# Rescheduling of the last retention chunk, the conformer gating on the Vector engine, and the weight splitting in the stick-breaking mixer

A Trainium2 kernel in raw Bass, reviewed for correctness before it was run.

## The reference

~~~python
import math
import jax, jax.numpy as jnp
from jax import lax
import numpy as np
D_MODEL = 1024
BATCH = 1
SEQ = 256
DEPTH = 4
CHUNK = 64
N_MIXERS = 3
N_RET = (DEPTH + 2) // 3
N_CONV = (DEPTH + 1) // 3
N_SB = DEPTH // 3
RET_HEADS = 4
RET_DK = D_MODEL // RET_HEADS
RET_DV = 2 * D_MODEL // RET_HEADS
ROPE_BASE = 10000.0
CONV_WIDTH = 31
SB_HEADS = 16
SB_DH = D_MODEL // SB_HEADS
SB_BLOCK = 128
D_FF = 4 * D_MODEL
EPS = 1e-6
def rms_norm(x, w):
    xf = x.astype(jnp.float32)
    y = xf * lax.rsqrt(jnp.mean(xf * xf, axis=-1, keepdims=True) + EPS)
    return (y * w.astype(jnp.float32)).astype(x.dtype)
def layer_norm(x, w, b):
    xf = x.astype(jnp.float32)
    mu = jnp.mean(xf, axis=-1, keepdims=True)
    var = jnp.mean(jnp.square(xf - mu), axis=-1, keepdims=True)
    y = (xf - mu) * lax.rsqrt(var + EPS)
    return y * w.astype(jnp.float32) + b.astype(jnp.float32)
def apply_rotary(t, seq_len):
    half = t.shape[-1] // 2
    inv_freq = ROPE_BASE ** (-jnp.arange(half, dtype=jnp.float32) / half)
    ang = jnp.arange(seq_len, dtype=jnp.float32)[:, None] * inv_freq[None, :]
    cos = jnp.cos(ang)[:, None, :]
    sin = jnp.sin(ang)[:, None, :]
    t1, t2 = t[..., :half], t[..., half:]
    return jnp.concatenate([t1 * cos - t2 * sin, t1 * sin + t2 * cos], axis=-1)
def retention_chunkwise(q, k, v):
    b, s, h, _ = q.shape
    n = s // CHUNK
    def to_chunks(t):
        return t.reshape(b, n, CHUNK, h, -1).transpose(1, 0, 3, 2, 4)
    log_g = jnp.log(1.0 - jnp.exp2(-5.0 - jnp.arange(h, dtype=jnp.float32)))
    idx = jnp.arange(CHUNK, dtype=jnp.float32)
    intra_decay = jnp.exp(log_g[:, None, None] * jnp.abs(idx[:, None] - idx[None, :]))
    q_decay = jnp.exp(log_g[:, None] * (idx + 1.0))[..., None]
    k_decay = jnp.exp(log_g[:, None] * (CHUNK - 1.0 - idx))[..., None]
    chunk_decay = jnp.exp(log_g * CHUNK)[:, None, None]
    def step(state, inp):
        qc, kc, vc = inp
        scores = jnp.einsum('bhcd,bhsd->bhcs', qc, kc) * intra_decay
        out = (jnp.einsum('bhcs,bhse->bhce', scores, vc)
               + jnp.einsum('bhcd,bhde->bhce', qc * q_decay, state))
        state = state * chunk_decay + jnp.einsum('bhsd,bhse->bhde', kc * k_decay, vc)
        return state, out
    state0 = jnp.zeros((b, h, q.shape[-1], v.shape[-1]), jnp.float32)
    _, out = lax.scan(step, state0, (to_chunks(q), to_chunks(k), to_chunks(v)))
    return out.transpose(1, 0, 3, 2, 4).reshape(b, s, h, -1)
def retention_mixer(xn, w_in, q_gain, k_gain, gn_w, gn_b, w_out):
    b, s, _ = xn.shape
    proj = xn @ w_in
    q, k, v, g = jnp.split(proj, [D_MODEL, 2 * D_MODEL, 4 * D_MODEL], axis=-1)
    q = rms_norm(q.reshape(b, s, RET_HEADS, RET_DK), q_gain).astype(jnp.float32)
    k = rms_norm(k.reshape(b, s, RET_HEADS, RET_DK), k_gain).astype(jnp.float32)
    v = v.reshape(b, s, RET_HEADS, RET_DV).astype(jnp.float32)
    q = apply_rotary(q, s)
    k = apply_rotary(k, s) * (RET_DK ** -0.5)
    y = retention_chunkwise(q, k, v)
    mu = jnp.mean(y, axis=-1, keepdims=True)
    var = jnp.mean(jnp.square(y - mu), axis=-1, keepdims=True)
    y = (y - mu) * lax.rsqrt(var + EPS)
    y = y * gn_w.astype(jnp.float32).reshape(RET_HEADS, RET_DV) + gn_b.astype(jnp.float32).reshape(RET_HEADS, RET_DV)
    y = y.reshape(b, s, 2 * D_MODEL).astype(xn.dtype)
    return (jax.nn.silu(g) * y) @ w_out
def conformer_conv_mixer(xn, pw1_w, pw1_b, dw_w, dw_b, ln_w, ln_b, pw2_w, pw2_b):
    h = xn @ pw1_w + pw1_b
    a, gate = jnp.split(h, 2, axis=-1)
    h = a * jax.nn.sigmoid(gate)
    h = lax.conv_general_dilated(
        h, dw_w[:, None, :].astype(h.dtype), window_strides=(1,),
        padding=[(CONV_WIDTH - 1, 0)],
        dimension_numbers=('NWC', 'WIO', 'NWC'),
        feature_group_count=D_MODEL) + dw_b
    h = layer_norm(h, ln_w, ln_b)
    h = jax.nn.silu(h).astype(xn.dtype)
    return h @ pw2_w + pw2_b
def stick_breaking_mixer(xn, w_in, q_gain, k_gain, w_out):
    b, s, _ = xn.shape
    proj = xn @ w_in
    q, k, v = jnp.split(proj, 3, axis=-1)
    q = rms_norm(q.reshape(b, s, SB_HEADS, SB_DH), q_gain).astype(jnp.float32).transpose(0, 2, 1, 3)
    k = rms_norm(k.reshape(b, s, SB_HEADS, SB_DH), k_gain).astype(jnp.float32).transpose(0, 2, 1, 3)
    v = v.reshape(b, s, SB_HEADS, SB_DH).astype(jnp.float32).transpose(0, 2, 1, 3)
    scale = SB_DH ** -0.5
    outs = []
    for b0 in range(0, s, SB_BLOCK):
        kend = b0 + SB_BLOCK
        z = jnp.einsum('bhqd,bhkd->bhqk', q[:, :, b0:kend], k[:, :, :kend]) * scale
        t_idx = b0 + jnp.arange(SB_BLOCK)
        s_idx = jnp.arange(kend)
        mask = s_idx[None, :] < t_idx[:, None]
        log_1mb = jnp.where(mask, jax.nn.log_sigmoid(-z), 0.0)
        log_w = jax.nn.log_sigmoid(z) + lax.cumsum(log_1mb, axis=3, reverse=True) - log_1mb
        a = jnp.where(mask, jnp.exp(log_w), 0.0)
        outs.append(jnp.einsum('bhqk,bhkd->bhqd', a, v[:, :, :kend]))
    y = jnp.concatenate(outs, axis=2).transpose(0, 2, 1, 3).reshape(b, s, D_MODEL).astype(xn.dtype)
    return y @ w_out
def squared_relu_mlp(xn, w1, w2):
    h = jax.nn.relu(xn @ w1)
    return (h * h) @ w2
def first_inputs(seed: int = 0) -> dict:
    key = jax.random.key(seed)
    ks = iter(jax.random.split(key, 32))
    f32 = jnp.float32
    def nrm(shape, scale):
        return jax.random.normal(next(ks), shape, f32) * scale
    def gain(shape):
        return 1.0 + 0.02 * jax.random.normal(next(ks), shape, f32)
    D = D_MODEL
    return {
        "x": jax.random.normal(next(ks), (BATCH, SEQ, D), f32),
        "norm_mix": gain((DEPTH, D)),
        "norm_ffn": gain((DEPTH, D)),
        "ret_w_in": nrm((N_RET, D, 6 * D), D ** -0.5),
        "ret_q_norm": gain((N_RET, RET_DK)),
        "ret_k_norm": gain((N_RET, RET_DK)),
        "ret_gn_w": gain((N_RET, 2 * D)),
        "ret_gn_b": nrm((N_RET, 2 * D), 0.01),
        "ret_w_out": nrm((N_RET, 2 * D, D), (2 * D) ** -0.5),
        "conv_pw1_w": nrm((N_CONV, D, 2 * D), D ** -0.5),
        "conv_pw1_b": nrm((N_CONV, 2 * D), 0.01),
        "conv_dw_w": nrm((N_CONV, CONV_WIDTH, D), CONV_WIDTH ** -0.5),
        "conv_dw_b": nrm((N_CONV, D), 0.01),
        "conv_ln_w": gain((N_CONV, D)),
        "conv_ln_b": nrm((N_CONV, D), 0.01),
        "conv_pw2_w": nrm((N_CONV, D, D), D ** -0.5),
        "conv_pw2_b": nrm((N_CONV, D), 0.01),
        "sb_w_in": nrm((N_SB, D, 3 * D), D ** -0.5),
        "sb_q_norm": gain((N_SB, SB_DH)),
        "sb_k_norm": gain((N_SB, SB_DH)),
        "sb_w_out": nrm((N_SB, D, D), D ** -0.5),
        "ffn_w1": nrm((DEPTH, D, D_FF), D ** -0.5),
        "ffn_w2": nrm((DEPTH, D_FF, D), D_FF ** -0.5),
        "final_norm": gain((D,)),
    }
def first_block(x, norm_mix, norm_ffn,
              ret_w_in, ret_q_norm, ret_k_norm, ret_gn_w, ret_gn_b, ret_w_out,
              conv_pw1_w, conv_pw1_b, conv_dw_w, conv_dw_b, conv_ln_w, conv_ln_b, conv_pw2_w, conv_pw2_b,
              sb_w_in, sb_q_norm, sb_k_norm, sb_w_out,
              ffn_w1, ffn_w2, final_norm):
    for i in range(DEPTH):
        kind = i % N_MIXERS
        j = i // N_MIXERS
        h = rms_norm(x, norm_mix[i])
        if kind == 0:
            m = retention_mixer(h, ret_w_in[j], ret_q_norm[j], ret_k_norm[j],
                                ret_gn_w[j], ret_gn_b[j], ret_w_out[j])
        elif kind == 1:
            m = conformer_conv_mixer(h, conv_pw1_w[j], conv_pw1_b[j], conv_dw_w[j], conv_dw_b[j],
                                     conv_ln_w[j], conv_ln_b[j], conv_pw2_w[j], conv_pw2_b[j])
        else:
            m = stick_breaking_mixer(h, sb_w_in[j], sb_q_norm[j], sb_k_norm[j], sb_w_out[j])
        x = x + m
        x = x + squared_relu_mlp(rms_norm(x, norm_ffn[i]), ffn_w1[i], ffn_w2[i])
    return rms_norm(x, final_norm)
DEPTH_2 = 2
CONV_WIDTH_2 = D_MODEL
CONV_K = 3
POOL_WIDTH = D_MODEL
POOL_GROUPS = 4
POOL_WINDOWS = (2, 4, 8, 16)
N_HEADS = 16
N_KV_HEADS = 4
HEAD_DIM = D_MODEL // N_HEADS
WINDOW = 128
BLOCK = 128
N_BUCKETS = 32
MAX_DISTANCE = 128
N_BRANCHES = 3
D_FF_2 = -(-8 * D_MODEL // (3 * 256)) * 256
NEG_INF = -1e30
Q_WIDTH = N_HEADS * HEAD_DIM
KV_WIDTH = N_KV_HEADS * HEAD_DIM
IN_SIZES = (CONV_WIDTH_2, CONV_WIDTH_2, CONV_WIDTH_2, POOL_WIDTH, Q_WIDTH, KV_WIDTH, KV_WIDTH,
            D_MODEL, D_MODEL, D_MODEL)
IN_TOTAL = sum(IN_SIZES)
def rms_norm_2(x, g):
    xf = x.astype(jnp.float32)
    y = xf * lax.rsqrt(jnp.mean(xf * xf, axis=-1, keepdims=True) + EPS)
    return (y * g.astype(jnp.float32)).astype(x.dtype)
def split_points():
    pts, acc = [], 0
    for s in IN_SIZES[:-1]:
        acc += s
        pts.append(acc)
    return pts
def t5_bucket(rel):
    half = N_BUCKETS // 2
    max_exact = half // 2
    ret = jnp.where(rel > 0, half, 0)
    n = jnp.abs(rel)
    nf = jnp.maximum(n, 1).astype(jnp.float32)
    large = max_exact + (jnp.log(nf / max_exact) / math.log(MAX_DISTANCE / max_exact)
                         * (half - max_exact)).astype(jnp.int32)
    large = jnp.minimum(large, half - 1)
    return ret + jnp.where(n < max_exact, n, large)
def short_conv_mixer(b_gate, c_gate, xin, conv_w, w_out):
    u = c_gate * xin
    y = lax.conv_general_dilated(u, conv_w, window_strides=(1,),
                                 padding=[(CONV_K // 2, CONV_K // 2)],
                                 dimension_numbers=("NWC", "WIO", "NWC"),
                                 feature_group_count=u.shape[-1])
    return (b_gate * y) @ w_out
def multiscale_pool_mixer(u, w_pool, pool_scale):
    B, S, W = u.shape
    cg = W // POOL_GROUPS
    uf = u.astype(jnp.float32).reshape(B, S, POOL_GROUPS, cg)
    cs = jnp.pad(jnp.cumsum(uf, axis=1), ((0, 0), (1, 0), (0, 0), (0, 0)))
    t = jnp.arange(S)
    outs = []
    for gi, w in enumerate(POOL_WINDOWS):
        lo = jnp.maximum(t - w // 2, 0)
        hi = jnp.minimum(t + (w - 1 - w // 2), S - 1)
        csg = cs[:, :, gi]
        s = jnp.take(csg, hi + 1, axis=1) - jnp.take(csg, lo, axis=1)
        cnt = (hi - lo + 1).astype(jnp.float32)[None, :, None]
        outs.append(s / cnt - uf[:, :, gi])
    p = jnp.stack(outs, axis=2).astype(u.dtype)
    y = jnp.einsum("bsgc,gcd->bsgd", p, w_pool).reshape(B, S, W)
    return y * pool_scale
def windowed_gqa(q, k, v, rel_bias, sink):
    B, S, _ = q.shape
    nb = S // BLOCK
    G = N_HEADS // N_KV_HEADS
    qb = q.reshape(B, nb, BLOCK, N_KV_HEADS, G, HEAD_DIM)
    pad = ((0, 0), (BLOCK, BLOCK), (0, 0))
    kp = jnp.pad(k, pad).reshape(B, nb + 2, BLOCK, N_KV_HEADS, HEAD_DIM)
    vp = jnp.pad(v, pad).reshape(B, nb + 2, BLOCK, N_KV_HEADS, HEAD_DIM)
    kb = jnp.concatenate([kp[:, :-2], kp[:, 1:-1], kp[:, 2:]], axis=2)
    vb = jnp.concatenate([vp[:, :-2], vp[:, 1:-1], vp[:, 2:]], axis=2)
    scores = jnp.einsum("bnqhgd,bnkhd->bhgnqk", qb, kb,
                        preferred_element_type=jnp.float32) * (HEAD_DIM ** -0.5)
    qi = jnp.arange(BLOCK)[:, None]
    kj = jnp.arange(3 * BLOCK)[None, :]
    rel = kj - BLOCK - qi
    bias = rel_bias[t5_bucket(rel)].astype(jnp.float32)
    bias = jnp.transpose(bias, (2, 0, 1)).reshape(N_KV_HEADS, G, 1, BLOCK, 3 * BLOCK)
    kabs = jnp.arange(nb)[:, None, None] * BLOCK + kj[None] - BLOCK
    valid = (jnp.abs(rel)[None] <= WINDOW) & (kabs >= 0) & (kabs < S)
    scores = jnp.where(valid, scores + bias, NEG_INF)
    sink_l = sink.astype(jnp.float32).reshape(N_KV_HEADS, G, 1, 1, 1)
    m = jnp.maximum(jnp.max(scores, axis=-1, keepdims=True), sink_l)
    p = jnp.exp(scores - m)
    denom = jnp.sum(p, axis=-1, keepdims=True) + jnp.exp(sink_l - m)
    p = (p / denom).astype(v.dtype)
    out = jnp.einsum("bhgnqk,bnkhd->bnqhgd", p, vb)
    return out.reshape(B, S, N_HEADS * HEAD_DIM)
def hybrid_layer(x, w_in, conv_w, w_a_out, w_pool, pool_scale, w_attn_out, sink, w_o,
                 g_mix, g_ffn, w_gu, w_down, rel_bias):
    h = rms_norm_2(x, g_mix)
    proj = h @ w_in
    b_a, c_a, x_a, u_p, q, k, v, ga, gp, gt = jnp.split(proj, split_points(), axis=-1)
    y_a = short_conv_mixer(b_a, c_a, x_a, conv_w, w_a_out)
    y_p = multiscale_pool_mixer(u_p, w_pool, pool_scale)
    y_t = windowed_gqa(q, k, v, rel_bias, sink) @ w_attn_out
    merged = jax.nn.sigmoid(ga) * y_a + jax.nn.sigmoid(gp) * y_p + jax.nn.sigmoid(gt) * y_t
    x = x + merged @ w_o
    h2 = rms_norm_2(x, g_ffn)
    gate, up = jnp.split(h2 @ w_gu, [D_FF_2], axis=-1)
    return x + (jax.nn.silu(gate) * up) @ w_down
def second_inputs(seed: int = 0) -> dict:
    key = jax.random.key(seed)
    ks = jax.random.split(key, 16)
    nrm = lambda k, shape, scale: jax.random.normal(k, shape, jnp.float32) * scale
    cg = POOL_WIDTH // POOL_GROUPS
    return {
        "x": nrm(ks[0], (BATCH, SEQ, D_MODEL), 1.0),
        "w_in": nrm(ks[1], (DEPTH_2, D_MODEL, IN_TOTAL), D_MODEL ** -0.5),
        "conv_w": nrm(ks[2], (DEPTH_2, CONV_K, 1, CONV_WIDTH_2), CONV_K ** -0.5),
        "w_a_out": nrm(ks[3], (DEPTH_2, CONV_WIDTH_2, D_MODEL), CONV_WIDTH_2 ** -0.5),
        "w_pool": nrm(ks[4], (DEPTH_2, POOL_GROUPS, cg, cg), cg ** -0.5),
        "pool_scale": 1.0 + nrm(ks[5], (DEPTH_2, POOL_WIDTH), 0.02),
        "w_attn_out": nrm(ks[6], (DEPTH_2, Q_WIDTH, D_MODEL), Q_WIDTH ** -0.5),
        "attn_sink": nrm(ks[7], (DEPTH_2, N_HEADS), 0.5),
        "w_o": nrm(ks[8], (DEPTH_2, D_MODEL, D_MODEL), D_MODEL ** -0.5),
        "g_mix": 1.0 + nrm(ks[9], (DEPTH_2, D_MODEL), 0.02),
        "g_ffn": 1.0 + nrm(ks[10], (DEPTH_2, D_MODEL), 0.02),
        "w_gu": nrm(ks[11], (DEPTH_2, D_MODEL, 2 * D_FF_2), D_MODEL ** -0.5),
        "w_down": nrm(ks[12], (DEPTH_2, D_FF_2, D_MODEL), D_FF_2 ** -0.5),
        "rel_bias": nrm(ks[13], (N_BUCKETS, N_HEADS), 0.5),
        "g_final": 1.0 + nrm(ks[14], (D_MODEL,), 0.02),
    }
def second_block(x, w_in, conv_w, w_a_out, w_pool, pool_scale, w_attn_out, attn_sink, w_o,
              g_mix, g_ffn, w_gu, w_down, rel_bias, g_final):
    for layer in range(DEPTH_2):
        x = hybrid_layer(x, w_in[layer], conv_w[layer], w_a_out[layer], w_pool[layer],
                         pool_scale[layer], w_attn_out[layer], attn_sink[layer], w_o[layer],
                         g_mix[layer], g_ffn[layer], w_gu[layer], w_down[layer], rel_bias)
    return rms_norm_2(x, g_final)
def setup_inputs(seed=0):
    out = dict(first_inputs(seed))
    for name, value in second_inputs(seed + 1).items():
        if name != "x":
            out[name + "_2"] = value
    return out
def reference(
    x, norm_mix, norm_ffn, ret_w_in, ret_q_norm, ret_k_norm, ret_gn_w, ret_gn_b, ret_w_out,
    conv_pw1_w, conv_pw1_b, conv_dw_w, conv_dw_b, conv_ln_w, conv_ln_b, conv_pw2_w, conv_pw2_b,
    sb_w_in, sb_q_norm, sb_k_norm, sb_w_out, ffn_w1, ffn_w2, final_norm, w_in_2, conv_w_2,
    w_a_out_2, w_pool_2, pool_scale_2, w_attn_out_2, attn_sink_2, w_o_2, g_mix_2, g_ffn_2,
    w_gu_2, w_down_2, rel_bias_2, g_final_2,
):
    x = first_block(
        x, norm_mix, norm_ffn, ret_w_in, ret_q_norm, ret_k_norm, ret_gn_w, ret_gn_b, ret_w_out,
        conv_pw1_w, conv_pw1_b, conv_dw_w, conv_dw_b, conv_ln_w, conv_ln_b, conv_pw2_w,
        conv_pw2_b, sb_w_in, sb_q_norm, sb_k_norm, sb_w_out, ffn_w1, ffn_w2, final_norm,
    )
    return second_block(
        x, w_in_2, conv_w_2, w_a_out_2, w_pool_2, pool_scale_2, w_attn_out_2, attn_sink_2,
        w_o_2, g_mix_2, g_ffn_2, w_gu_2, w_down_2, rel_bias_2, g_final_2,
    )
_drawn_inputs = setup_inputs
def setup_inputs(seed=0):
    import zlib
    import numpy as np
    out = dict(_drawn_inputs(seed))
    spreads = {}
    factors = {'ret_gn_b': 4.958,
     'conv_pw1_b': 7.506,
     'conv_dw_b': 3.756,
     'conv_ln_w': 3.452,
     'conv_ln_b': 7.954,
     'conv_pw2_b': 4.692,
     'sb_q_norm': 8.0,
     'sb_k_norm': 8.0,
     'pool_scale_2': 5.308,
     'attn_sink_2': 8.0,
     'g_ffn_2': 3.052,
     'g_final_2': 8.071,
     'rel_bias_2': 3.796}
    for name, (base, spread) in spreads.items():
        noise = np.random.default_rng([zlib.crc32(name.encode()), seed]).standard_normal(out[name].shape)
        drawn = base * np.exp(spread * noise) if base else spread * noise
        out[name] = __import__('jax').numpy.asarray(drawn.astype(out[name].dtype))
    for name, factor in factors.items():
        out[name] = (out[name] * factor).astype(out[name].dtype)
    return out
~~~

## The kernel before

This version passed the check below.

Parts that the change does not touch are left out, as marked.

~~~python
import numpy as np
import concourse.bass as bass
from concourse import mybir
F32 = mybir.dt.float32
F32R = mybir.dt.float32r
ALU = mybir.AluOpType
ACT = mybir.ActivationFunctionType
AX = mybir.AxisListType
P = 128
D = 1024
SEQ = 256
KT = D // P
UNIT = 4096
EPS = 1e-6
NEG = -1e30
RET_HEADS, RET_DK, RET_DV, CHUNK = 4, 256, 512, 64
SB_HEADS, SB_DH = 16, 64
TAPS = 31
D_FF2 = 2816
N_HEADS, N_KV, HEAD_DIM, WINDOW = 16, 4, 64, 128
POOL_WINDOWS = (2, 4, 8, 16)
FFN1_CHUNKS = 8
FFN2_CHUNKS = D_FF2 // 256
HYBRID_UNITS = 24
# ... lines 25 to 75 left out
def lay_out_weights(a):
# ... lines 77 to 79 left out
    def rows_on_partitions(w):
        k, n = w.shape
        return w.reshape(k // P, P, n).transpose(1, 0, 2).reshape(P, -1)
    def cols(w, first, second=None):
        second = first + 256 if second is None else second
        unit(rows_on_partitions(w[:, first:first + 256]), rows_on_partitions(w[:, second:second + 256]))
    def tokens(w, first, second=None):
        second = first + 256 if second is None else second
        w = np.concatenate([w[:, first:first + 256], w[:, second:second + 256]], axis=1)
# ... lines 89 to 226 left out
def build_program(nc, stream, columns, x_in, rows, tables, rel_bias, scratch, out):
# ... lines 228 to 233 left out
    with ctx:
        def sb(name, shape, dt=F32):
            return ctx.enter_context(nc.sbuf_tensor(name, shape, dt))
        def sem(name):
            return ctx.enter_context(nc.semaphore(name))
# ... lines 239 to 261 left out
        acc = ctx.enter_context(nc.psum_tensor("acc", [P, 2, D], F32))
        pair = [ctx.enter_context(nc.psum_tensor(f"pair{i}", [P, 1024], F32)) for i in range(2)]
# ... lines 264 to 313 left out
        def colv(name, i, n=1):
            return cols[:, col_at[name] + i:col_at[name] + i + n]
        def four(s):
            return slice(4 * s, 4 * s + 4)
        def tiles(ap, t=SEQ):
            return ap.rearrange("p (k t) -> p k t", t=t)
        R_Q, R_K = tiles(work[:, 0:2048]), tiles(work[:, 2048:4096])
        R_DECAY = work[:, 4096:5632].rearrange("p (h t) -> p h t", h=RET_HEADS)
        R_COS, R_SIN = (work[:, a:a + 256].rearrange("p (a d) -> p a d", a=2) for a in (5632, 5888))
        R_GAIN = work[:, 6144:6656].rearrange("p (g d) -> p g d", g=2)
        R_V = work[:, 10240:12288].rearrange("p (b a d) -> p b a d", b=2, a=2)
        R_SG = work[:, 8192:10240].rearrange("p (b a d) -> p b a d", b=2, a=2)
        R_S = work[:, 7680:8064]
        R_GN = work[:, 12288:13312].rearrange("p (g d) -> p g d", g=2)
        R_N = work[:, 13312:14336].rearrange("p (a d) -> p a d", a=2)
        R_T = work[:, 14336:15360].rearrange("p (a d) -> p a d", a=2)
        R_ROT = work[:, 6656:7680].rearrange("p (a d) -> p a d", a=2)
        UW = SEQ + TAPS - 1
        C_U = tiles(work[:, 0:KT * UW], UW)
        C_Y, C_SQ = tiles(work[:, 2304:4352]), tiles(work[:, 0:2048])
        C_MEAN = work[:, 6400:6528]
        C_M = work[:, 6528:6784]
        C_B = work[:, 6784:7808]
        C_PE_TILES = (3, 5, 7)
        C_SPACE = [(work, 10240, 48), (work, 4352, 16), (work, 7808, 19),
                   (val[:].rearrange("p b n -> p (b n)"), 0, 10)]
        C_DIAG = [region[:, a + P * i:a + P * (i + 1)] for region, a, n in C_SPACE for i in range(n)]
        S_QA, S_QB, S_K = (tiles(work[:, a:a + 2048]) for a in (0, 2048, 4096))
        S_V = work[:, 6144:8192].rearrange("p (a d) -> p a d", a=2)
        S_MASK, S_BOUND = work[:, 14336:14720], work[:, 14720:15104]
        S_TRI, S_ONES = work[:, 15104:15232], work[:, 15232:15360]
        S_GAIN = work[:, 15360:15488].rearrange("p (g d) -> p g d", g=2)
        S_Z, S_L = (work[:, a:a + 3072].rearrange("p (b h t) -> p b h t", b=4, h=2) for a in (8192, 11264))
        H_MERGED = work[:, 0:2048].rearrange("p (i n) -> p i n", i=2)
        H_SIG = work[:, 2048:4096].rearrange("p (i n) -> p i n", i=2)
        H_U = tiles(work[:, 4096:6160], SEQ + 2)
        H_CV = tiles(work[:, 6160:8208])
        H_UP = work[:, 8208:10256].rearrange("p (a d) -> p a d", a=2)
        H_POOL = work[:, 10256:12304].rearrange("p (g a t) -> p g a t", g=4, a=2)
        H_QA, H_QB = tiles(work[:, 4096:6144]), tiles(work[:, 6144:8192])
        H_S = [work[:, a:a + 1024].rearrange("p (g t) -> p g t", t=SEQ) for a in (8208, 9232, 15360)]
        H_PT = work[:, 10256:12304].rearrange("p (b h a t) -> p b h a t", b=2, h=2, a=2)
        H_K = tiles(work[:, 12304:12816])
        H_V = work[:, 12816:13328].rearrange("p (a d) -> p a d", a=2)
        H_BIAS = work[:, 13328:14864].rearrange("p (b h r) -> p b h r", b=2, h=2)
        H_SINK = work[:, 14864:14896].rearrange("p (j g) -> p j g", g=4)
        ROW = work[:, 15360:16384]
        B_HOT, B_REL, B_VEC = work[:, 15360:15872], work[:, 8064:8192], work[:, 15872:16384]
        TABLES_BIAS, TABLES_RET, TABLES_CONV, TABLES_SB, TABLES_HYBRID = 6, (6, 16), 7, 12, (18, 20)
        ATTN_OUT = [n_units - 2 * FFN2_CHUNKS * (2 - layer) - HYBRID_UNITS * (1 - layer) - 4 for layer in range(2)]
        CONV_FIRST = 16 + 2 * FFN1_CHUNKS
        ZEROED_CONV, ZEROED_SB, ZEROED_EDGES, ZEROED_Q = 4, 7, (9, 13), (11, 15)
        @block.sync
        def _(sp):
            S = Place()
# ... lines 369 to 410 left out
        def _(pool):
            S = Place()
# ... lines 413 to 416 left out
            def zero(ap, value=0.0):
                pool.memset(ap, value).then_inc(zeroed, 1)
                pool.wait_ge(zeroed, S.due("zeroed"))
            def region_free():
                pool.wait_ge(released, S.due("released"))
# ... lines 422 to 511 left out
        def _(pe):
            S = Place()
# ... lines 514 to 533 left out
            def await_chunks(n):
                S.c += n
                pe.wait_ge(act_lo_done, S.at(S.c, "c"))
            def three(o, a_hi, a_lo, b_hi, b_lo, start, stop):
                mm(o, a_hi, b_hi, start=start, stop=False)
                mm(o, a_hi, b_lo, start=False, stop=False)
                return mm(o, a_lo, b_hi, start=False, stop=stop)
            def unit_f(a_hi=act_hi, a_lo=act_lo, middle=None):
                o = open_pair()
                for piece in range(2):
# ... lines 544 to 644 left out
            def retention(with_bias):
                uses = []
                for i in range(4):
                    if i == 0:
                        first_unit("T")
                    else:
                        if i == 3 and with_bias:
                            pe.wait_ge(table, 16 * TABLES_BIAS)
                            pe.wait_ge(zeroed, 2)
                            mm(acc[:, 0, 0:512], B_REL, B_HOT, start=True, stop=True).then_inc(bias_product, 1)
                        unit_t()
# ... lines 656 to 689 left out
            def conformer():
                convolved = {}
                def convolve(n, unit_use):
                    k = C_PE_TILES[n]
                    pe.wait_ge(diag_ready, TAPS * (n + 1))
# ... lines 695 to 699 left out
                    convolved[k] = S.p - 1
                pe.wait_ge(zeroed, ZEROED_CONV)
                first_unit("F")
                unit_f(middle=turn_first)
# ... lines 704 to 729 left out
            def stick_breaking():
# ... lines 731 to 738 left out
                for i in range(6):
# ... lines 740 to 748 left out
                    if i == 4:
                        pe.wait_ge(zeroed, ZEROED_SB)
                        await_drained(uses[0])
                        await_drained(uses[2])
# ... lines 753 to 786 left out
            def hybrid(layer):
# ... lines 788 to 864 left out
                def first_scores():
                    pe.wait_ge(zeroed, ZEROED_Q[layer])
                    for use in qkv:
                        await_drained(use)
# ... lines 869 to 903 left out
        def _(act):
            S = Place()
            run = nc.scalar.activation
            def split_piece(v, piece):
# ... lines 908 to 911 left out
                run(w_hi[slot][:, part], raw[slot][:, part], ACT.Copy).then_inc(hi_done, 1)
            def ahead(v):
                while S.split <= min(v, n_units - 1):
                    split_piece(S.split, 0)
# ... lines 916 to 921 left out
            def use(by_unit=True):
# ... lines 923 to 925 left out
                return pair[slot], drained[slot], slot
            def await_pair():
                act.wait_ge(pair_full, S.f)
            def result(first=False):
# ... lines 930 to 934 left out
                o, done, slot = use(False)
                await_pair()
                return o, done, slot
            def await_drained(p):
                act.wait_ge(drained[p % 2], S.at(p // 2 + 1, "p", 1, 2))
            def link(ins):
                ins.then_inc(sca, 1)
                act.wait_ge(sca, S.due("sca"))
            def round_chunk(dst, src=None):
                if src is None:
                    n = dst.shape[1] * dst.shape[2]
                    src = tiles(val[:, S.c % 2, 0:n])
                run(dst, src, ACT.Copy).then_inc(act_hi_done, 1)
                S.c += 1
            def hid(k_n=4):
                at = 4 * (S.c % 2)
                return hid_hi[:, at:at + k_n, :]
# ... lines 952 to 980 left out
            def mlp1():
# ... lines 982 to 993 left out
                mlp_walk(act, S, FFN1_CHUNKS, {"u": 4, "split": 4, "p": 2, "c": 2, "v": 2},
                         lambda: make(False), lambda first: make(True), last_b)
            def last_b():
                S.u += 1
            def mlp2():
                def make(ahead_too):
                    o, done, slot = result(not ahead_too)
                    run(gate[:, slot, 0:512], o[:, 0:512], ACT.Silu).then_inc(gate_ready, 1)
                    if ahead_too:
                        split_piece(S.u + 1, 0)
                    await_drained(S.p - 1)
                    round_chunk(hid(2))
                    if ahead_too:
                        split_piece(S.u + 1, 1)
                        S.split += 1
                        S.u += 1
                mlp_walk(act, S, FFN2_CHUNKS, {"u": 4, "split": 4, "p": 2, "c": 2},
                         lambda: make(False), lambda first: make(True), last_b)
            def retention():
                def rotate_evac(i):
                    o, done, _ = use(False)
                    await_pair()
                    dst = (R_Q, R_K)[i // 2][:, four(i % 2), :]
                    run(dst, tiles(o[:]), ACT.Copy, scale=1.0 if i < 2 else RET_DK ** -0.5).then_inc(done, 1)
                for i in range(4):
                    next_unit()
# ... lines 1020 to 1023 left out
                        cs = slice(SEQ * g, SEQ * (g + 1))
                        last = run(gate[:, slot, cs], xs[:, i % 2, cs], ACT.Square, scale=RET_DK ** -0.5,
                                   accum_out=ss[:, g:g + 1])
                    last.then_inc(ss_ready, 1)
                    if i:
                        rotate_evac(i - 1)
                    roots(4)
                for h in range(RET_HEADS + 1):
                    if h < RET_HEADS:
                        next_unit()
                        o, done, _ = use()
                        run(R_V[:, h % 2, :, :], o[:].rearrange("p (a d) -> p a d", a=2), ACT.Copy).then_inc(done, 1)
                    if h == 0:
                        rotate_evac(3)
                    else:
                        use(False)
                        await_drained(S.p - 1)
                        round_chunk(hid())
                    if h < RET_HEADS:
                        use(False)
                        next_unit()
                        o, done, _ = use()
                        run(R_SG[:, h % 2, :, :], o[:].rearrange("p (a d) -> p a d", a=2), ACT.Silu).then_inc(done, 1)
                        use(False)
                        roots(2)
                    if h > 0:
                        if h < RET_HEADS:
                            ahead(S.u + 1)
                        S.u += 1
            def conformer():
                def convolved(n):
                    o, done, _ = use(False)
                    await_pair()
                    k = C_PE_TILES[n]
                    run(C_Y[:, k, :], o[:, 0:SEQ], ACT.Identity, bias=colv("dw_b", k)).then_inc(done, 1)
                for i in range(4):
# ... lines 1060 to 1064 left out
                    if i == 2:
                        convolved(0)
                ahead(S.u + 1)
                convolved(1)
                convolved(2)
                for i in range(2):
                    act.wait_ge(centred, S.due("centred"))
                    run(C_SQ[:, four(i), :], C_Y[:, four(i), :], ACT.Square).then_inc(squared, 1)
                use(False)
                use(False)
                act.wait_ge(rinv_ready, S.due("rinv_ready"))
                run(C_M, C_M, ACT.Sqrt).then_inc(rstd_ready, 1)
                for i in range(2):
                    act.wait_ge(normed, S.due("normed"))
                    for k in range(4 * i, 4 * i + 4):
                        last = run(val[:, S.c % 2, SEQ * (k % 4):SEQ * (k % 4 + 1)], C_Y[:, k, :], ACT.Silu,
                                   scale=colv("ln_w", k), bias=colv("ln_b", k))
                    link(last)
                    round_chunk(act_hi[:, four(i), :])
                S.u += 2
            def stick_breaking():
                def turned_evac(i):
                    o, done, _ = use(False)
                    await_pair()
                    o = tiles(o[:])
                    if i < 2:
                        run(S_QA[0:64, four(i), :], o[0:64, :, :], ACT.Copy, scale=SB_DH ** -0.5)
                        run(S_QB[64:128, four(i), :], o[64:128, :, :], ACT.Copy, scale=SB_DH ** -0.5).then_inc(done, 1)
                    else:
                        run(S_K[:, four(i % 2), :], o, ACT.Copy).then_inc(done, 1)
                def exp_abs(j):
                    for i in range(2):
# ... lines 1097 to 1110 left out
                for i in range(6):
                    if i == 5:
                        ahead(S.u + 1)
                        exp_abs(0)
                        softplus(0)
                    next_unit()
                    o, done, slot = use()
                    if i < 4:
                        run(xs[:, i % 2, :], o[:], ACT.Copy).then_inc(done, 1)
                        await_drained(S.p - 1)
                        run(gate[:, slot, :], xs[:, i % 2, :], ACT.Square, scale=SB_DH ** -0.5).then_inc(ss_ready, 1)
                    else:
                        run(S_V[:, :, 512 * (i - 4):512 * (i - 3)], o[:].rearrange("p (a d) -> p a d", a=2),
                            ACT.Copy).then_inc(done, 1)
                    if 1 <= i <= 4:
                        turned_evac(i - 1)
                    if i < 4:
                        roots(16)
                ahead(S.u + 1)
                def weights(j):
                    for i in range(2):
                        act.wait_ge(logw_ready, S.due("logw_ready"))
                        w = S_Z[:, (j + i) % 4, :, :]
                        run(w, w, ACT.Exp).then_inc(weights_ready, 1)
                def chunk(i, last_use):
                    await_drained(last_use)
                    round_chunk(hid_hi[:, four(i), :])
                base = S.p
                for j in range(0, 8, 2):
                    if j + 2 < 8:
                        exp_abs(j + 2)
                    if j == 4:
                        chunk(0, base + 7)
                    weights(j)
                    if j + 2 < 8:
                        softplus(j + 2)
                S.p, S.f = base + 16, S.f + 16
                chunk(1, S.p - 1)
                S.u += 2
            def hybrid(layer):
                for i in range(4):
                    o, done, slot = result(i == 0)
                    run(gate[:, slot, 0:512], o[:, 0:512], ACT.Copy).then_inc(gate_ready, 1)
                for i in range(2):
                    next_unit()
                    use()
                    await_drained(S.p - 1)
                    round_chunk(hid_hi[:, four(i), :])
                def sigmoid(i):
                    next_unit()
                    o, done, slot = use()
                    run(H_SIG[:, i, :], o[:], ACT.Sigmoid).then_inc(done, 1)
                for i in range(2):
                    sigmoid(i)
                    ahead(S.u + 1)
                    S.u += 1
                    use()
# ... lines 1168 to 1173 left out
                for i in range(2):
                    use(False)
                    await_drained(S.p - 1)
                    round_chunk(hid_hi[:, four(i), :])
                sigmoid(1)
                ahead(S.u + 1)
                S.u += 1
                use()
                use()
                for i in range(2):
                    next_unit()
                    o, done, slot = use()
                    o = tiles(o[:])
                    if i == 0:
                        act.wait_ge(zeroed, ZEROED_Q[layer])
                    run(H_QA[0:64, four(i), :], o[0:64, :, :], ACT.Copy)
                    run(H_QB[64:128, four(i), :], o[64:128, :, :], ACT.Copy).then_inc(done, 1)
                next_unit()
                o, done, slot = use()
# ... lines 1193 to 1248 left out
        def _(dve):
            S = Place()
            tt, ts, stt, copy = (nc.vector.tensor_tensor, nc.vector.tensor_scalar,
                                 nc.vector.scalar_tensor_tensor, nc.vector.tensor_copy)
            def split_piece(v, piece):
                slot, part = v % 2, place_of(v, piece)
                dve.wait_ge(hi_done, S.at(2 * v + 1 + piece, "u", 2))
                tt(w_lo[slot][:, part], raw[slot][:, part], w_hi[slot][:, part].bitcast(F32),
                   ALU.subtract).then_inc(lo_done, 1)
            def ahead(v):
                while S.split <= min(v, n_units - 1):
                    split_piece(S.split, 0)
# ... lines 1261 to 1285 left out
            def link(ins):
                ins.then_inc(vec, 1)
                dve.wait_ge(vec, S.due("vec"))
            def rest_chunk(hi, lo, src=None):
                if src is None:
                    n = hi.shape[1] * hi.shape[2]
                    src = tiles(val[:, S.c % 2, 0:n])
                S.c += 1
                dve.wait_ge(act_hi_done, S.at(S.c, "c"))
                tt(lo, src, hi.bitcast(F32), ALU.subtract).then_inc(act_lo_done, 1)
            def rest_hid(at, k_n=4):
                rest_chunk(hid_hi[:, at:at + k_n, :], hid_lo[:, at:at + k_n, :])
            def by_tile(name, i, n=4, t=SEQ):
                return colv(name, i, n).unsqueeze(2).broadcast_to([P, n, t])
            def inverse(dst, src, scale=1.0):
                link(ts(dst, src, scale, EPS, ALU.mult, ALU.add))
                nc.vector.reciprocal(dst, dst).then_inc(rinv_ready, 1)
            def await_roots():
                dve.wait_ge(rstd_ready, S.due("rstd_ready"))
            def release():
                nc.vector.memset(small[:, 120:121], 0.0).then_inc(released, 1)
            def add_bias(bias):
                dve.wait_ge(table, 16 * TABLES_CONV)
# ... lines 1309 to 1325 left out
            def norm(name, add=True, row=False):
# ... lines 1327 to 1331 left out
                for a in range(2):
# ... lines 1333 to 1343 left out
                    await_roots()
                    ts(xs[:, a, :], x[:, a, :], rstd[:, a:a + 1], None, ALU.mult).then_inc(xs_ready, 1)
                    if not add and a == 1:
                        ahead(S.u)
# ... lines 1348 to 1356 left out
            def mlp1():
                release()
                def make(ahead_too):
                    _, _, slot = result(not ahead_too)
                    await_drained(S.p - 1)
                    S.v += 1
                    tt(val[:, S.c % 2, :], gate[:, slot, :], gate[:, slot, :], ALU.mult).then_inc(value_ready, 1)
                    if ahead_too:
                        split_piece(S.u + 1, 0)
# ... lines 1366 to 1372 left out
            def mlp2():
                release()
                def make(ahead_too):
                    o, done, slot = result(not ahead_too)
                    S.g += 1
                    dve.wait_ge(gate_ready, S.at(S.g, "g"))
                    tt(val[:, S.c % 2, 0:512], o[:, 512:1024], gate[:, slot, 0:512], ALU.mult).then_inc(done, 1)
                    if ahead_too:
                        split_piece(S.u + 1, 0)
# ... lines 1382 to 1386 left out
                mlp_walk(dve, S, FFN2_CHUNKS, {"u": 4, "split": 4, "p": 2, "c": 2, "g": 2},
                         lambda: make(False), lambda first: make(True), last_b)
            def retention(layer):
                dve.wait_ge(table, 16 * TABLES_RET[layer])
# ... lines 1391 to 1416 left out
                    dve.wait_ge(ss_ready, S.due("ss_ready"))
                    if i:
                        use(False)
                    rotate(i, S.p - 1)
                if layer == 0:
                    dve.wait_ge(bias_product, 1)
                    copy(B_VEC, acc[:, 0, 0:512]).then_inc(bias_vec, 1)
                for h in range(RET_HEADS + 1):
                    if h < RET_HEADS:
                        next_unit()
                        use()
                    if h == 0:
                        use(False)
                    else:
                        o, done = fetch_pair()
                        copy(val[:, S.c % 2, :], o[:]).then_inc(done, 1)
                        rest_hid(4 * (S.c % 2))
                    if h == RET_HEADS:
                        split_piece(S.split, 1)
                        S.split += 1
                    if h < RET_HEADS:
                        o, done = fetch_pair()
                        tt(R_S, o[:, 0:SEQ + P], R_DECAY[:, h, :], ALU.mult).then_inc(done, 1)
                        next_unit()
                        use()
                        gate_use = S.p - 1
                        o, done = fetch_pair()
                        o = o[:].rearrange("p (a d) -> p a d", a=2)
                        for a in range(2):
                            last = nc.vector.bn_stats(stats[:, a, :], o[:, a, :])
                        link(last)
                        for a in range(2):
                            last = nc.vector.bn_aggr(mean_var[:, a, :], stats[:, a, :])
                        link(last)
                        inverse(rinv[:, 0:2], mean_var[:, :, 1])
# ... lines 1452 to 1456 left out
                        await_drained(S.p - 1)
                        if 0 < h < RET_HEADS - 1:
                            ahead(S.u + 1)
                        dve.wait_ge(gn_rows, 32 * S.due("gn_rows"))
                        link(tt(R_T, R_T, R_GN[:, 0:1, :].broadcast_to([P, 2, RET_DV]), ALU.mult))
                        ins = tt(R_T, R_T, R_GN[:, 1:2, :].broadcast_to([P, 2, RET_DV]), ALU.add)
                        link(ins)
                        if h < RET_HEADS - 1:
                            release()
                        await_drained(gate_use)
                        tt(R_N, R_T, R_SG[:, h % 2, :, :], ALU.mult).then_inc(gated_ready, 1)
                    if h > 0:
                        if h < RET_HEADS - 1:
                            ahead(S.u + 1)
                        elif h < RET_HEADS:
                            split_piece(S.split, 0)
                        S.u += 1
            def conformer(layer):
                def convolve(first, second):
                    for m in range(TAPS):
                        for k in (first, second):
                            if m == 0:
                                ins = ts(C_Y[:, k, :], C_U[:, k, 0:SEQ], colv("dw_w", k), colv("dw_b", k),
                                         ALU.mult, ALU.add)
                            else:
                                ins = stt(C_Y[:, k, :], C_U[:, k, m:m + SEQ], colv("dw_w", KT * m + k),
                                          C_Y[:, k, :], ALU.mult, ALU.add)
                        if m < TAPS - 1:
                            link(ins)
                        else:
                            ins.then_inc(conv_ready, 2)
                def convolve_one(k):
                    for m in range(TAPS):
                        dst = C_Y[:, k, :] if m % 2 == 0 else C_M
                        src = C_U[:, k, m:m + SEQ]
                        w = colv("dw_w", KT * m + k)
                        if m == 0:
                            ins = ts(dst, src, w, colv("dw_b", k), ALU.mult, ALU.add)
                        elif m == 1:
                            ins = ts(dst, src, w, None, ALU.mult)
                        else:
                            ins = stt(dst, src, w, dst, ALU.mult, ALU.add)
                        if m % 2 or m == TAPS - 1:
                            link(ins)
                    tt(C_Y[:, k, :], C_Y[:, k, :], C_M, ALU.add).then_inc(conv_ready, 1)
                dve.wait_ge(zeroed, ZEROED_CONV)
                for i in range(4):
                    o, done, slot = result(i == 0)
                    if i == 0:
                        S.split += 3
                    S.g += 1
                    dve.wait_ge(gate_ready, S.g)
                    for t in range(2):
                        last = stt(C_U[:, 2 * i + t, TAPS - 1:UW], o[:, SEQ * t:SEQ * (t + 1)],
                                   colv("pw1_b", 2 * i + t), gate[:, slot, SEQ * t:SEQ * (t + 1)], ALU.add, ALU.mult)
                    last.then_inc(done, 1)
                    await_drained(S.p - 1)
                    if i == 0:
                        convolve_one(0)
                    elif i == 1:
                        convolve_one(1)
                    elif i == 2:
                        use(False)
                        convolve(2, 4)
                    else:
                        convolve_one(6)
                use(False)
                use(False)
                o, done = fetch_pair()
                mean = o[:, 0:SEQ].unsqueeze(1).broadcast_to([P, 4, SEQ])
                tt(C_Y[:, 0:4, :], C_Y[:, 0:4, :], mean, ALU.subtract).then_inc(centred, 1)
                tt(C_Y[:, 4:8, :], C_Y[:, 4:8, :], mean, ALU.subtract).then_inc(done, 1)
                await_drained(S.p - 1)
                release_centred()
                o, done = fetch_pair()
                ts(C_M, o[:, 0:SEQ], EPS, None, ALU.add).then_inc(done, 1)
                await_drained(S.p - 1)
                nc.vector.reciprocal(C_M, C_M).then_inc(rinv_ready, 1)
                await_roots()
                for i in range(2):
                    tt(C_Y[:, four(i), :], C_Y[:, four(i), :], C_M.unsqueeze(1).broadcast_to([P, 4, SEQ]),
                       ALU.mult).then_inc(normed, 1)
                for i in range(2):
                    rest_chunk(act_hi[:, four(i), :], act_lo[:, four(i), :])
                S.u += 2
                add_bias(C_B)
                dve.wait_ge(lo_done, 2 * S.split)
            def release_centred():
                nc.vector.memset(small[:, 121:122], 0.0).then_inc(centred, 1)
            def split_heads(ap, i):
                return slice(64 * i, 64 * i + 64)
            def head_outputs(o, done, j):
                for i in range(2):
                    rows_i = slice(64 * i, 64 * i + 64)
                    last = copy(val[rows_i, S.c % 2, SEQ * (j % 4):SEQ * (j % 4 + 1)], o[rows_i, 512 * i:512 * i + SEQ])
                last.then_inc(done, 1)
            def stick_breaking(layer):
# ... lines 1554 to 1559 left out
                for i in range(6):
                    if i == 5:
                        ahead(S.u + 1)
                        masked(0)
                        masked(1)
# ... lines 1565 to 1568 left out
                    slot = (S.p - 1) % 2
                    if i >= 1 and i <= 4:
                        use(False)
                    if i < 4:
                        def groups(ap):
                            return ap.rearrange("p (g d) -> p g d", d=SB_DH)
                        link(nc.vector.tensor_reduce(ss[:, 0:16], groups(gate[:, slot, :]), AX.X, ALU.add))
                        inverse(rinv[:, 0:16], ss[:, 0:16])
                        await_roots()
                        link(tt(groups(xs[:, i % 2, :]), groups(xs[:, i % 2, :]),
                                rstd[:, 0:16].unsqueeze(2).broadcast_to([P, 16, SB_DH]), ALU.mult))
                        if i >= 2:
                            await_drained(uses[i - 2])
                        tt(groups(val[:, i % 2, :]), groups(xs[:, i % 2, :]),
                           S_GAIN[:, i // 2:i // 2 + 1, :].broadcast_to([P, 16, SB_DH]), ALU.mult).then_inc(qk_ready, 1)
                    if i == 0:
                        uses = []
                    elif i <= 4:
                        uses.append(S.p - 1)
                ahead(S.u + 1)
                def log_weights(j, p):
                    dve.wait_ge(pair_full, base_f + p - base + 1)
                    m = S_Z[:, j % 4, :, :]
                    tt(m, m, pair[p % 2][:].rearrange("p (h t) -> p h t", h=2)[:, :, 0:SEQ + P],
                       ALU.subtract).then_inc(drained[p % 2], 1)
                    await_drained(p)
                    tt(m, m, S_BOUND.unsqueeze(1).broadcast_to([P, 2, SEQ + P]), ALU.min).then_inc(logw_ready, 1)
                def outputs(j, p):
                    dve.wait_ge(pair_full, base_f + p - base + 1)
                    head_outputs(pair[p % 2], drained[p % 2], j)
                base, base_f = S.p, S.f
                for j in range(0, 8, 2):
                    p = base + 2 * j
                    if j:
                        masked(j)
                        masked(j + 1)
                    log_weights(j, p)
                    log_weights(j + 1, p + 1)
                    if j == 4:
                        rest_hid(0)
                    outputs(j, p + 2)
                    outputs(j + 1, p + 3)
                S.p, S.f = base + 16, base_f + 16
                S.q += 8
                rest_hid(4)
                S.u += 2
            def hybrid(layer):
                dve.wait_ge(zeroed, ZEROED_EDGES[layer])
                for i in range(4):
                    o, done, slot = result(i == 0)
                    S.g += 1
                    dve.wait_ge(gate_ready, S.g)
                    tt(H_U[:, 2 * i:2 * i + 2, 1:SEQ + 1], tiles(o[:, 512:1024]), tiles(gate[:, slot, 0:512]),
                       ALU.mult).then_inc(done, 1)
                    await_drained(S.p - 1)
                    for m in range(3):
                        for k in (2 * i, 2 * i + 1):
                            w = colv(f"conv_w{layer}", KT * m + k)
                            src = H_U[:, k, m:m + SEQ]
                            if m == 0:
                                ins = ts(H_CV[:, k, :], src, w, None, ALU.mult)
                            else:
                                ins = stt(H_CV[:, k, :], src, w, H_CV[:, k, :], ALU.mult, ALU.add)
                        link(ins)
                for i in range(2):
                    next_unit()
                    o, done, slot = use()
                    tt(tiles(val[:, S.c % 2, :]), tiles(o[:]), H_CV[:, four(i), :], ALU.mult).then_inc(done, 1)
                    rest_hid(4 * i)
                release()
                def gated(i, first=False, scale=None):
                    o, done, slot = use()
                    dst = H_MERGED[:, i, :] if first else gate[:, slot, :]
                    if scale is None:
                        tt(dst, o[:], H_SIG[:, i, :], ALU.mult).then_inc(done, 1)
                    else:
# ... lines 1645 to 1648 left out
                    return slot
                def add(i, slot, done=None):
                    ins = tt(H_MERGED[:, i, :], H_MERGED[:, i, :], gate[:, slot, :], ALU.add)
                    if done is not None:
                        ins.then_inc(done, 1)
                for i in range(2):
                    ahead(S.u + 1)
                    S.u += 1
                    use()
# ... lines 1658 to 1666 left out
                for i in range(2):
                    o, done = fetch_pair()
                    copy(val[:, S.c % 2, :], o[:]).then_inc(done, 1)
                    rest_hid(4 * i)
                ahead(S.u + 1)
# ... lines 1672 to 1764 left out
def kernel(**inputs):
# ... lines 1766 to 1770 left out
    def given(name, array):
        array = np.ascontiguousarray(array)
        arrays[name] = array
        return nc.dram_tensor(name, array.shape, mybir.dt.from_np(array.dtype), kind="ExternalInput").ap()
# ... lines 1775 to 1780 left out
    scratch = nc.dram_tensor("bias_scratch", (N_HEADS, P, 512), F32).ap()
    out = nc.dram_tensor("out", (SEQ, D), F32, kind="ExternalOutput").ap()
# ... lines 1783 to 1787 left out
~~~

## The change

The change shortens three serial stretches without altering the arithmetic. The last retention head's transposed output is split into hi and lo parts straight from PSUM instead of through a copy in `val`. In the conformer, gating of the third and fourth projection results moves inside the running tap loops, so the Tensor and Scalar engines get their pair back sooner. In the stick-breaking mixer, the split of the second output-projection unit moves off the start of the head loop, to trip `j == 6` on the Scalar engine and to the end on the Vector engine.

~~~diff
--- before.py
+++ after.py
@@ -1035,11 +1035,15 @@
                         run(R_V[:, h % 2, :, :], o[:].rearrange("p (a d) -> p a d", a=2), ACT.Copy).then_inc(done, 1)
                     if h == 0:
                         rotate_evac(3)
                     else:
-                        use(False)
-                        await_drained(S.p - 1)
-                        round_chunk(hid())
+                        o, done, _ = use(False)
+                        if h < RET_HEADS:
+                            await_drained(S.p - 1)
+                            round_chunk(hid())
+                        else:
+                            await_pair()
+                            round_chunk(hid(), tiles(o[:]))
                     if h < RET_HEADS:
                         use(False)
                         next_unit()
                         o, done, _ = use()
@@ -1125,9 +1129,8 @@
                     if 1 <= i <= 4:
                         turned_evac(i - 1)
                     if i < 4:
                         roots(16)
-                ahead(S.u + 1)
                 def weights(j):
                     for i in range(2):
                         act.wait_ge(logw_ready, S.due("logw_ready"))
                         w = S_Z[:, (j + i) % 4, :, :]
@@ -1140,8 +1143,10 @@
                     if j + 2 < 8:
                         exp_abs(j + 2)
                     if j == 4:
                         chunk(0, base + 7)
+                    if j == 6:
+                        ahead(S.u + 1)
                     weights(j)
                     if j + 2 < 8:
                         softplus(j + 2)
                 S.p, S.f = base + 16, S.f + 16
@@ -1428,10 +1433,16 @@
                     if h == 0:
                         use(False)
                     else:
                         o, done = fetch_pair()
-                        copy(val[:, S.c % 2, :], o[:]).then_inc(done, 1)
-                        rest_hid(4 * (S.c % 2))
+                        half = four(S.c % 2)
+                        if h < RET_HEADS:
+                            copy(val[:, S.c % 2, :], o[:]).then_inc(done, 1)
+                            rest_chunk(hid_hi[:, half, :], hid_lo[:, half, :])
+                        else:
+                            rest_chunk(hid_hi[:, half, :], hid_lo[:, half, :], tiles(o[:]))
+                            dve.wait_ge(act_lo_done, S.c)
+                            nc.vector.memset(small[:, 122:123], 0.0).then_inc(done, 1)
                     if h == RET_HEADS:
                         split_piece(S.split, 1)
                         S.split += 1
                     if h < RET_HEADS:
@@ -1471,10 +1482,12 @@
                         elif h < RET_HEADS:
                             split_piece(S.split, 0)
                         S.u += 1
             def conformer(layer):
-                def convolve(first, second):
+                def convolve(first, second, middle):
                     for m in range(TAPS):
+                        if m == 26:
+                            middle()
                         for k in (first, second):
                             if m == 0:
                                 ins = ts(C_Y[:, k, :], C_U[:, k, 0:SEQ], colv("dw_w", k), colv("dw_b", k),
                                          ALU.mult, ALU.add)
@@ -1484,10 +1497,12 @@
                         if m < TAPS - 1:
                             link(ins)
                         else:
                             ins.then_inc(conv_ready, 2)
-                def convolve_one(k):
+                def convolve_one(k, middle=None):
                     for m in range(TAPS):
+                        if m == 16 and middle is not None:
+                            middle()
                         dst = C_Y[:, k, :] if m % 2 == 0 else C_M
                         src = C_U[:, k, m:m + SEQ]
                         w = colv("dw_w", KT * m + k)
                         if m == 0:
@@ -1498,10 +1513,9 @@
                             ins = stt(dst, src, w, dst, ALU.mult, ALU.add)
                         if m % 2 or m == TAPS - 1:
                             link(ins)
                     tt(C_Y[:, k, :], C_Y[:, k, :], C_M, ALU.add).then_inc(conv_ready, 1)
-                dve.wait_ge(zeroed, ZEROED_CONV)
-                for i in range(4):
+                def gated(i):
                     o, done, slot = result(i == 0)
                     if i == 0:
                         S.split += 3
                     S.g += 1
@@ -1510,17 +1524,17 @@
                         last = stt(C_U[:, 2 * i + t, TAPS - 1:UW], o[:, SEQ * t:SEQ * (t + 1)],
                                    colv("pw1_b", 2 * i + t), gate[:, slot, SEQ * t:SEQ * (t + 1)], ALU.add, ALU.mult)
                     last.then_inc(done, 1)
                     await_drained(S.p - 1)
-                    if i == 0:
-                        convolve_one(0)
-                    elif i == 1:
-                        convolve_one(1)
-                    elif i == 2:
+                    if i == 2:
                         use(False)
-                        convolve(2, 4)
-                    else:
-                        convolve_one(6)
+                dve.wait_ge(zeroed, ZEROED_CONV)
+                gated(0)
+                convolve_one(0)
+                gated(1)
+                convolve_one(1, lambda: gated(2))
+                convolve(2, 4, lambda: gated(3))
+                convolve_one(6)
                 use(False)
                 use(False)
                 o, done = fetch_pair()
                 mean = o[:, 0:SEQ].unsqueeze(1).broadcast_to([P, 4, SEQ])
@@ -1584,9 +1598,8 @@
                     if i == 0:
                         uses = []
                     elif i <= 4:
                         uses.append(S.p - 1)
-                ahead(S.u + 1)
                 def log_weights(j, p):
                     dve.wait_ge(pair_full, base_f + p - base + 1)
                     m = S_Z[:, j % 4, :, :]
                     tt(m, m, pair[p % 2][:].rearrange("p (h t) -> p h t", h=2)[:, :, 0:SEQ + P],
@@ -1610,8 +1623,9 @@
                     outputs(j + 1, p + 3)
                 S.p, S.f = base + 16, base_f + 16
                 S.q += 8
                 rest_hid(4)
+                ahead(S.u + 1)
                 S.u += 2
             def hybrid(layer):
                 dve.wait_ge(zeroed, ZEROED_EDGES[layer])
                 for i in range(4):
~~~

## The check

The check is the build for the chip, then a run in the instruction-level simulator with its race detector on. The run must end, and the outputs must be finite and agree with the reference within bounds. The ways it can end:

A. it passes
B. a data race: two accesses to the same memory (SBUF, PSUM or DRAM) that nothing orders, a PSUM bank conflict among them
C. a semaphore race: a wait that different increments can meet, or an increment or clear that is not ordered with a wait and can change what the wait sees
D. deadlock or hang: instructions wait on each other for ever, whether the build finds the cycle, the simulator stops, or the run times out
E. NaN or inf turns up in an output or on the way
F. wrong values: finite, but they differ from the reference by more than the check allows
G. a read of memory that was never written or still holds another tile's data, or an access out of bounds
H. the build refuses the kernel: no space, an operand or instruction that the hardware rules do not allow, or a check of the builder such as low-precision accumulation
I. the chip stops the program with an error

## The review, before the run

**Retention, last head: the pair in PSUM.** The pair now has two readers.
- ScalarE waits with `await_pair()` and runs `round_chunk(hid(), tiles(o[:]))`, which increments `act_hi_done`. `use(False)` followed by `await_pair()` is the pattern of `rotate_evac`, so `S.f` is right.
- VectorE enters `rest_chunk`, whose `dve.wait_ge(act_hi_done, ...)` precedes its only read. The two reads of the bank therefore never overlap, which the Trainium skill's PSUM page requires even for two readers.
- The pair is freed by `memset(small[:, 122:123]).then_inc(done, 1)` after `dve.wait_ge(act_lo_done, S.c)`, so `drained` implies that both reads finished. There is still one increment per use.
- `rest_chunk` has already advanced `S.c`, so the wait names this chunk. A bare counter outside the rolled loops is also how the code waits on `gate_ready` with `S.g`.

**`hid_hi` and `hid_lo` reuse.** ScalarE formerly waited on `drained`, which followed VectorE's wait on `pair_full`. It now waits on `pair_full` directly, so the ordering against TensorE's earlier reads is the same. `half = four(S.c % 2)` is evaluated before the increment and matches `hid()`. Shapes are [128, 4, 256] on all operands. The subtract has one PSUM input, which is legal. `val` simply goes unused for this chunk.

**Conformer: order of uses.** The sequence is gated 0, 1, 2, `use(False)`, gated 3, then two more `use(False)`, as before. Call these p0 to p6.
- `gate[slot]` for gated 3 shares a slot with gated 2. TensorE opens p4 only after p2 is drained, and VectorE's last `stt` performs that drain after its gate reads.
- Tiles 2 and 3 come from gated 1, 4 and 5 from gated 2, 6 and 7 from gated 3. `convolve(2, 4)` starts after gated 2, and `convolve_one(6)` after gated 3. Each `gated` ends in `await_drained(S.p - 1)`, so its writes have landed.

**Conformer: interrupted chains.** At `m == 16` the link after tap 15 has been awaited. Tap 14's write to `C_Y` came earlier on the same engine. At `m == 26` the link of tap 25 covers both tiles. `gated` touches neither `C_M` nor `C_Y`. `conv_ready` still rises by 1, 1, 2, 1.

**Conformer: deadlock.** Gated 3 needs p4, which needs p2 drained and p3's predecessor p1 drained. ScalarE's `convolved(0)` needs p3 and the diagonals. None of these waits for VectorE to finish a later tap. `S.split += 3` still runs inside gated 0, so later results split nothing on VectorE.

**Stick-breaking split.** Name the six input units u0 to u5 and the output units u6 and u7. u6 is still split at `i == 5`.
- In both new places `S.u` is still u6, so `ahead(S.u + 1)` splits u7, and `S.split` ends at u8 as before.
- The slot of u7 belonged to u5, whose completion was awaited by `next_unit()`. VectorE's lo half waits on `hi_done`.
- ScalarE's hi half waits on nothing that VectorE's later lo half provides. The next load into that raw slot is only delayed, and no work left in this mixer needs it.

**Least trusted place.** VectorE's `ahead` now follows `rest_hid(4)`. If TensorE waited for `lo_done` of u7 before the products of heads `j = 6, 7`, this would be a cycle, and that TensorE code is not shown. Output chunks are four K tiles each. ScalarE rounds the second only after all sixteen pair uses (`chunk(1, S.p - 1)`). A row-wise u7 would need that chunk, and a column-wise unit would need both chunks. Either way u7 comes last.

A smaller unknown is column 122 of `small`. Columns 120 and 121 already serve as dummy targets, so a neighbouring free one is plausible.

**Numerics.** The same fp32 values are rounded and subtracted, and the tap order per tile is unchanged.

Chances: A 88, B 3, C 1, D 4, E 0.5, F 1.5, G 1, H 1, I 0.

Forecast: A

## The result

The version passed the check.

## Which parts matter

Each of these was run through the same check:

- the change without its part at lines 1039 to 1041 (from `use(False)`) of the kernel before: deadlocked ("DeadlockException: Deadlock detected! / simulate(): machine quiescent with 18 timeline(s) still parked — deadlock: /   core 0 I-1019: parked on SemWait { wait: SyncWait { sync_type: semaphore, id: 151, ant_name: Some("released"), wait_mode: sem_ge_imm, wait_value: Some(4), wait_reg: None }, receive_overhead_ns: 8 }")

## Why

**Last retention head: two readers of one PSUM pair.** This is the part that a run decides. On the trip `h == RET_HEADS` the code order is now:
- ScalarE: `use(False)`, `await_pair()`, then `round_chunk(hid(), tiles(o[:]))`, which increments `act_hi_done`.
- VectorE: `fetch_pair()`, then inside `rest_chunk` first `dve.wait_ge(act_hi_done, S.at(S.c, "c"))` and then the subtract. Next come `dve.wait_ge(act_lo_done, S.c)` and `memset(small[:, 122:123], 0.0).then_inc(done, 1)`.

ScalarE waits only for the pair to be full, so its rounding can start. VectorE's read follows that rounding, so the two reads do not overlap. The pair is released only after the subtract has completed, so `drained` covers both readers.

**The part left out.** With the old ScalarE lines, ScalarE runs `use(False)`, then `await_drained(S.p - 1)`, then `round_chunk(hid())`. VectorE's new code is as listed above. ScalarE stops at `await_drained`; the increment it needs is on VectorE's memset. VectorE stops earlier than that memset, at its wait on `act_hi_done`; the increment it needs is on ScalarE's `round_chunk`, which comes after ScalarE's own wait. Each waits for something that the other does later, and the run deadlocked.

**What the message names.** It shows one of 18 parked timelines, a wait for `released` to reach 4. The only printed wait on `released` is the Pool engine's `region_free()`. Retention calls `release()` for `h` = 0, 1 and 2, and `mlp1` calls it at its start, behind the blocked trip. If no line left out releases as well, the fourth release is that one. The parked wait is then a consequence of the cycle and not a member of it.

**Earlier heads.** For `0 < h < RET_HEADS` both engines keep the copy through `val`: VectorE's copy drains the pair, and ScalarE waits for the drain before it rounds. The branch condition is the same on both engines, so they agree on every trip. A condition that differed on one trip would bring back the same cycle, or let ScalarE round the pair while VectorE copies it (not run).

**Conformer.** `gated(2)` now runs inside `convolve_one(1)` and `gated(3)` inside `convolve(2, 4)`.
- The uses keep their order: 0, 1, 2, the `use(False)` for the TensorE convolution, 3.
- Tiles 4 and 5 are written by `gated(2)` before `convolve(2, 4)` reads tile 4. Tiles 6 and 7 are written by `gated(3)` before `convolve_one(6)`.
- Each `gated` waits at `await_drained(S.p - 1)` after its last write, so its writes have landed.
- `gated` touches neither `C_M` nor `C_Y`, so the interrupted accumulations are intact.

Starting `convolve_one(6)` before `gated(3)` would read tile 6 before this mixer had written it (not run).

**Stick-breaking.** Both calls of `ahead(S.u + 1)` still stand before `S.u += 2`, so they split the same unit as before. VectorE's half waits on `hi_done`, which ScalarE raises at `j == 6`, and ScalarE there waits for nothing that this VectorE call provides. Moving VectorE's call after `S.u += 2` would aim it two units further (not run).

**Not settled.** Only ScalarE's side of the retention part was removed alone. That the conformer and stick-breaking moves are free of cycles follows from the pass; TensorE's side of both is largely left out above. No time was shown, so any gain is open.

## On a chip

The Trainium skill's PSUM page says that two engines on the same bank and quadrant at once raise an error on the chip even when both only read, so the last retention pair relies on the `act_hi_done` wait there too. Nothing shown settles whether the new schedule is faster on a chip.

## The review in hindsight

The forecast was right. The deciding step was to put the two engines' statements for the last retention pair in order: ScalarE "now waits on `pair_full` directly", VectorE's wait on `act_hi_done` "precedes its only read", and "`drained` implies that both reads finished". Those three facts make the chain run one way, and the run with the old ScalarE lines shows what happens when the first is missing.

There is one omission. The review treated the new ScalarE wait as an ordering matter and did not say that it was indispensable. Once VectorE drains the pair only after `act_lo_done`, the old `await_drained(S.p - 1)` closes a cycle. Both halves of that cycle stand in the printed code. The review's paragraph on deadlock covered the conformer and its least trusted place was the stick-breaking split, while the deadlock in the run with the old ScalarE lines lay in the retention handshake.

The doubt about stick-breaking was fairly marked as resting on TensorE lines not shown. The pass closes it for this version.

## What to carry to other kernels

When a change moves the point at which a buffer is released, list every wait on that release and ask whether the waiter must act before the release can happen. Here the release moved behind the lo half, which waits for the hi half, so the engine that makes the hi half could no longer wait for the release. In a deadlock report with many parked timelines, the wait that is named may lie downstream; look for the engines whose next increments stand behind one another's waits. When two engines read one PSUM bank, order the reads with a semaphore as if one were a write.
